# A change to a kernel

A Trainium2 kernel in raw Bass. Each change is traced through the code before it is run; then its result is given, and at the end why.

## The inputs

From the reference program:

~~~python
D_MODEL = 1024
BATCH = 1
SEQ = 1024
DEPTH = 1
CHUNK = 64
Q_BLOCK = 128
MEM_LEN = 256
EPS = 1e-6
MLA_HEADS = 4
MLA_Q_RANK = 256
MLA_KV_RANK = 128
MLA_NOPE = 64
MLA_ROPE = 32
MLA_V = 128
ROPE_THETA = 10000.0
FOX_HEADS = 4
FOX_DIM = 64
CHK_HEADS = 4
CHK_DIM = 64
CHK_LEFT = 8
BAND = (CHK_LEFT + 1) * CHUNK
REL_MAX = 128
REL_SIZE = (CHUNK - 1) + REL_MAX + 1
A_WIDTH = MLA_HEADS * MLA_V
B_WIDTH = FOX_HEADS * FOX_DIM
C_WIDTH = CHK_HEADS * CHK_DIM
MIX_WIDTH = A_WIDTH + B_WIDTH + C_WIDTH
IN_SIZES = (MLA_Q_RANK, MLA_KV_RANK, MLA_ROPE,
            B_WIDTH, B_WIDTH, B_WIDTH, FOX_HEADS,
            C_WIDTH, C_WIDTH, C_WIDTH)
IN_WIDTH = sum(IN_SIZES)
IN_SPLIT_POINTS = tuple(int(v) for v in np.cumsum(IN_SIZES)[:-1])
CROSS_HEADS = 4
CROSS_DIM = 128
CROSS_WIDTH = CROSS_HEADS * CROSS_DIM
FFN_HIDDEN = ((-(-(8 * D_MODEL) // 3) + 255) // 256) * 256
DEPTH_2 = 2
N_A = DEPTH_2 // 2
N_B = DEPTH_2 - N_A
EXPAND = 2
A_WIDTH_2 = EXPAND * D_MODEL
def setup_inputs(seed=0):
    out = dict(first_inputs(seed))
    for name, value in second_inputs(seed + 1).items():
        if name != "x":
            out[name + "_2"] = value
    return out
def setup_inputs(seed=0):
    import zlib
    import numpy as np
    out = dict(_drawn_inputs(seed))
    spreads = {}
    factors = {'norm_cross': 8.0,
     'norm_mem': 8.0,
     'norm_g_2': 4.283,
     'ada_b_2': 3.867,
     'a_scale_2': 3.146,
     'kv_norm_g_2': 8.0,
     'kv_ada_b_2': 8.0,
     'b_sinks_2': 50.548,
     'rel_bias_2': 3.385}
    for name, (base, spread) in spreads.items():
        noise = np.random.default_rng([zlib.crc32(name.encode()), seed]).standard_normal(out[name].shape)
        drawn = base * np.exp(spread * noise) if base else spread * noise
        out[name] = jnp.asarray(drawn.astype(out[name].dtype))
    for name, factor in factors.items():
        out[name] = (out[name] * factor).astype(out[name].dtype)
    return out
~~~

## The kernel

This version passes the check below. Parts that the changes do not touch are left out, as marked.

~~~python
from contextlib import ExitStack
import numpy as np
import concourse.bass as bass
from concourse import mybir
F32 = mybir.dt.float32
F32R = mybir.dt.float32r
BF16 = mybir.dt.bfloat16
ALU = mybir.AluOpType
ACT = mybir.ActivationFunctionType
AX = mybir.AxisListType
P = 128
D = 1024
T = 1024
NK = D // P
HALF = 512
QT = T // P
# ... lines 17 to 19 left out
HEADS = 4
NOPE, ROPE, MLA_DV = 64, 32, 128
HD = 64
FFN_TILES = 22
HID = 4
FFN_GROUPS = FFN_TILES // HID
FFN_REST = FFN_TILES - HID * FFN_GROUPS
POOL_GROUPS = 4
CHUNK = 64
CHK_SPAN = 640
# ... lines 30 to 42 left out
S_FFN = S_CO + 4
FFN_STRIPS = 3 * HID
S_FFN_FULL = S_FFN + 3 * FFN_REST
S_POOL = S_FFN + 3 * FFN_TILES
POOL_STRIPS = 14
S_KV = S_POOL + POOL_GROUPS * POOL_STRIPS
# ... lines 49 to 59 left out
C_ID, C_ONE, C_CNT, C_EPS = 0, P, 2 * P, 2 * P + 64
# ... lines 61 to 63 left out
def build(nc, dram, out):
    ctx = ExitStack()
    with ctx:
        def sem(name):
            return ctx.enter_context(nc.semaphore(name))
        def sb(name, shape, dt=F32):
            return ctx.enter_context(nc.sbuf_tensor(name, shape, dt))
        def shared(tensors):
            with ExitStack() as phase:
                return [phase.enter_context(nc.sbuf_tensor(n, s, d)) for n, s, d in tensors]
# ... lines 74 to 77 left out
        sink_row = sb("sink_row", [P, SWA_HEADS])
        ystat = sb("ystat", [P, 3, 24])
        adav = sb("adav", [P, 64])
# ... lines 81 to 86 stand in the diff
        split_lo = sb("split_lo", [P, 2, 8, P], F32R)
        ident, ones = cf[:, C_ID:C_ID + P], cf[:, C_ONE:C_ONE + P]
        eps, eps_squared = cf[:, C_EPS:C_EPS + 1], cf[:, C_EPS + 1:C_EPS + 2]
# ... lines 90 to 92 left out
        def col(name, i=0, n=1):
            return cols[:, COLS[name] + i:COLS[name] + i + n]
# ... lines 95 to 97 left out
        _, p1, pt1 = shared([("mla_qkv", [P, 3 * HEADS, T], F32), ("p1", [P, 4, HALF], F32), ("pt1", [P, 4, HALF], F32)])
# ... lines 99 to 102 left out
        xT = sb("xT", [P, NK, T])
        ytok = xT
        (mem_k, mem_v, vbc, chk_bias, aug_q, aug_k, sq, sq_sum, rms, fox_q, fox_k, chk_q, chk_k) = shared([
            ("mem_k", [P, HEADS, MEM], F32), ("mem_v", [P, 2, HALF], F32), ("vbc", [P, QT, HALF], F32),
            ("chk_bias", [P, HEADS, CHK_SPAN], F32), ("aug_q", [P, T], BF16), ("aug_k", [P, T], BF16),
            ("sq", [P, T], F32), ("sq_sum", [P, T], F32), ("rms", [P, T], F32),
            ("fox_q", [P, 2, T], F32), ("fox_k", [P, 2, T], F32), ("chk_q", [P, 2, T], F32),
            ("chk_k", [P, 2, T], F32)])
        (_, _, _, _, _, _, _, _, mem_raw, mem_hi, mem_lo) = shared([
            ("w1", [P, HEADS, MEM], F32), ("w2", [P, 2, HALF], F32), ("w3", [P, QT, HALF], F32),
            ("w4", [P, HEADS, CHK_SPAN], F32), ("w5", [P, 2, T], BF16),
            ("w6", [P, 2, HALF], F32), ("w7", [P, 2, HALF], F32), ("w8", [P, 2, HALF], F32),
            ("mem_raw", [P, NK, MEM], F32), ("mem_hi", [P, NK, MEM], F32R), ("mem_lo", [P, NK, MEM], F32R)])
        (_, _, cross_q, p2, pt2, osb2, sq2, sq_sum2, rms2) = shared([
            ("w9", [P, HEADS, MEM], F32), ("w10", [P, 2, HALF], F32), ("cross_q", [P, HEADS, T], F32),
            ("p2", [P, 4, MEM], F32), ("pt2", [P, 4, MEM], F32), ("osb2", [P, 2, HALF], F32),
            ("sq2", [P, T], F32), ("sq_sum2", [P, T], F32), ("rms2", [P, T], F32)])
# ... lines 120 to 128 stand in the diff
            ("pool_b", [P, T + 16], F32)])
        (swa_q, swa_z, swa_k, swa_v, osb3, gtmp) = shared([
            ("swa_q", [P, NK, T], F32), ("swa_z", [P, NK, T], F32), ("swa_k", [P, 2, T], F32),
            ("swa_v", [P, QT, P], F32), ("osb3", [P, HALF], F32), ("gtmp", [P, HALF], F32)])
        (sq5, sq_sum5, rms5, tmp5, out_sb) = shared([
            ("sq5", [P, T], F32), ("sq_sum5", [P, T], F32), ("rms5", [P, T], F32), ("tmp5", [P, 2, T], F32),
            ("out_sb", [P, NK, T], F32)])
        ps = ctx.enter_context(nc.psum_tensor("ps", [P, 8 * HALF], F32))
        def bank(b, n=HALF, at=0):
            return ps[:, b * HALF + at:b * HALF + at + n]
        def pair(p):
            return ps[:, 2 * p * HALF:2 * (p + 1) * HALF]
# ... lines 141 to 146 left out
        strip_done = [sem(f"strip_done{q}") for q in range(2)]
# ... lines 148 to 156 left out
        feat_evac, h_free = sem("feat_evac"), sem("h_free")
# ... lines 158 to 165 left out
        ffn_gate, ffn_silu, ffn_mul, ffn_done, ffn_hi, ffn_lo, ffn_tile, ffn_res = (sem(n) for n in (
            "ffn_gate", "ffn_silu", "ffn_mul", "ffn_done", "ffn_hi", "ffn_lo", "ffn_tile", "ffn_res"))
        cact_ready, ada_summed, ada_cols, ada_read, ada_ready = (sem(n) for n in (
            "cact_ready", "ada_summed", "ada_cols", "ada_read", "ada_ready"))
        ada_loaded = [sem(f"ada_loaded{r}") for r in range(3)]
        pool_pad, pool_u, pool_p, pool_phi, pool_plo, pool_sz = (sem(n) for n in (
            "pool_pad", "pool_u", "pool_p", "pool_phi", "pool_plo", "pool_sz"))
        pool_tile, pool_g, pool_yhi, pool_ylo, pool_res = (sem(n) for n in (
            "pool_tile", "pool_g", "pool_yhi", "pool_ylo", "pool_res"))
        kv_k, kv_vt, kv_turned, kv_v, bin_q, bin_z = (sem(n) for n in (
            "kv_k", "kv_vt", "kv_turned", "kv_v", "bin_q", "bin_z"))
# ... lines 177 to 182 stand in the diff
                eng.wait_ge(semaphore, value)
        def strip_split(eng, s, i=0, per=0):
            eng.wait_ge(split_ready[s % 2], s // 2 + 1 + (per // 2) * i)
        def strip_through(eng, s, i=0, per=0):
            eng.wait_ge(strip_done[s % 2], s // 2 + 1 + (per // 2) * i)
        def rows(ap):
            return ap.bitcast(F32)
# ... lines 190 to 204 stand in the diff
                act.wait_ge(n["sem"]["added"], n["added"] + k - 1)
            act.activation(n["sq"] if k else n["sq_sum"], n["src"](k), ACT.Square, scale=scale).then_inc(n["sem"]["squared"], 1)
        def norm_add(dve, n, k):
            dve.wait_ge(n["sem"]["squared"], n["squared"] + k + 1)
            if k >= 2:
                dve.wait_ge(n["sem"]["added"], n["added"] + k - 1)
            dve.tensor_tensor(n["sq_sum"], n["sq_sum"], n["sq"], ALU.add).then_inc(n["sem"]["added"], 1)
        def late_tiles(o):
            return [k for k in ((o - 1, o) if o == NK - 2 else (o - 1,)) if 0 < k and o < NK - 1]
        def norm_sum(pe, n):
            if n["nk"] > 1:
# ... lines 216 to 233 stand in the diff
            split_total["split"] += len(order)
            split_total["scaled"] += len(order) if norm else 0
            return p
        def split_high(act, p, k):
            i = p["at"][k]
            if p["norm"]:
                act.wait_ge(norm_scaled, p["scaled"] + i + 1)
                src = p["tmp"][:, i % 2, :]
                if p["shift"] is None:
                    ins = act.copy(p["hi"](k), src)
                else:
                    ins = act.activation(p["hi"](k), src, ACT.Identity, bias=p["shift"](k))
            else:
                ins = act.activation(p["hi"](k), p["src"](k), ACT.Copy, scale=p["gain"](k))
            ins.then_inc(norm_hi, 1)
        def split_scale(dve, p, k):
            i = p["at"][k]
            dve.wait_ge(norm_lo, p["split"] + i - 1)
            dve.scalar_tensor_tensor(out=p["tmp"][:, i % 2, :], in0=p["src"](k), scalar=p["gain"](k), in1=p["norm"]["rms"],
                                     op0=ALU.mult, op1=ALU.mult).then_inc(norm_scaled, 1)
        def split_low(dve, p, k):
            i = p["at"][k]
            dve.wait_ge(norm_hi, p["split"] + i + 1)
            hi = rows(p["hi"](k))
            if p["norm"]:
                dve.scalar_tensor_tensor(out=p["lo"](k), in0=p["tmp"][:, i % 2, :], scalar=p["shift"](k), in1=hi,
                                         op0=ALU.add, op1=ALU.subtract).then_inc(norm_lo, 1)
# ... lines 261 to 272 stand in the diff
        h_hi_tile, h_lo_tile = (lambda k: h_hi[:, k, :]), (lambda k: h_lo[:, k, :])
        in_order = list(range(NK))
        cross_order = [4, 5, 6, 0, 1, 2, 3, 7]
        def stat_pair(p):
            return ps[:, 2 * p * HALF:2 * (p + 1) * HALF]
        n_mix = norm_plan(x_tile, NK, sq[:, :], sq_sum[:, :], rms[:, :], stat_pair(3))
        n_cq = norm_plan(lambda k: mraw[:, k, :], 2, sq[:, :], sq_sum[:, :], sq_sum[:, :], stat_pair(2))
# ... lines 280 to 289 stand in the diff
        sp_ckv = split_plan([0], lambda k: mraw[:, 2, :], lambda k: kv_hi[:, :], lambda k: kv_lo[:, :], lambda k: ones[:, 0:1])
# ... lines 291 to 300 stand in the diff
            spans = [(a, min(a + HALF, width)) for a in range(0, width, HALF)]
            for j, (w, hi, lo) in enumerate(pieces):
                if before:
                    before(j)
                first, last = start and j == 0, stop and j == len(pieces) - 1
                w_hi, w_lo = split_hi[:, slot, w, :], split_lo[:, slot, w, :]
                for a, b in spans:
                    pe.matmul(acc[:, a:b], w_hi, hi[:, a:b], start=first, stop=False)
                    pe.matmul(acc[:, a:b], w_hi, lo[:, a:b], start=False, stop=False)
                for a, b in spans:
                    mm = pe.matmul(acc[:, a:b], w_lo, hi[:, a:b], start=False, stop=last)
                if free and j < len(pieces) - 1:
                    mm.then_inc(free, 1)
            return mm
        def product_values(pe, accs, slot, kk, hi, lo, first, last):
            w_hi = split_hi[:, slot, 4 * kk:4 * kk + 4, :].rearrange("p a n -> p (a n)")
            w_lo = split_lo[:, slot, 4 * kk:4 * kk + 4, :].rearrange("p a n -> p (a n)")
            for t, acc in enumerate(accs):
# ... lines 319 to 321 left out
                mm = pe.matmul(acc, lo[:, tok], w_hi, start=False, stop=last)
            return mm
# ... lines 324 to 329 stand in the diff
            "scored", "biased", "max_ready", "exp_done", "turned", "copied_dve", "copied_act", "weighted", "inverse", "normed",
            "sink_arg", "sink_exp", "o_turned", "o_mid", "o_hi", "o_lo")}
        attention_total = {s: 0 for s in attention_sem}
        def reached(eng, a, what, n):
            if n > 0:
                eng.wait_ge(a[what], a["base"][what] + n)
# ... lines 336 to 377 left out
        def batch_copied(eng, a, b):
            kind, n, _ = a["batches"][b]
# ... lines 380 to 452 left out
                dve.tensor_tensor_reduce(unit_probs(a, u), s, unit["bias"], 1.0, -3.0e38,
                                         ALU.add, ALU.max, rowmax[:, u:u + 1]).then_inc(a["biased"], 1)
# ... lines 455 to 461 left out
            def copy(u):
                for b, w, b0, nb in a["of_unit"][u]:
                    if a["batches"][b][0] == "dve":
                        reached(dve, a, "turned", w + 1)
                        reached(dve, a, "weighted", w - 3)
                        dve.tensor_copy(a["pt"][:, w % 4, 0:nb * P], bank(4 + b % 2, nb * P)).then_inc(a["copied_dve"], 1)
# ... lines 468 to 540 left out
            def copy(u):
                for b, w, b0, nb in a["of_unit"][u]:
                    if a["batches"][b][0] == "act":
                        reached(act, a, "turned", w + 1)
                        reached(act, a, "weighted", w - 3)
                        act.copy(a["pt"][:, w % 4, 0:nb * P], bank(4 + b % 2, nb * P)).then_inc(a["copied_act"], 1)
# ... lines 547 to 572 left out
        def unit(scores, n, values, bias=None, sink=None, sink_index=None):
# ... lines 574 to 719 left out
        def _(pool):
            def split(r, i=0):
# ... lines 722 to 725 left out
                pool.tensor_tensor(hi, raw[:, r, :], ones[:, 0:1].to_broadcast([P, D]), ALU.mult).then_inc(hi_split, 1)
                pool.wait_ge(hi_split, 2 * i + r + 1)
                pool.tensor_tensor(lo, raw[:, r, :], rows(hi), ALU.subtract).then_inc(split_ready[r], 1)
            pool.wait_ge(consts_in, 16 * 2)
            for r in range(2):
                split(r)
# ... lines 732 to 738 stand in the diff
        @block.tensor
        def _(pe):
            for j in range(4):
                s = S_MEMK + j
                strip_split(pe, s)
                product(pe, bank(j // 2, MEM, (j % 2) * MEM), s % 2,
                        [(k, mem_hi[:, k, :], mem_lo[:, k, :]) for k in range(NK)], MEM,
                        before=as_split(pe, sp_mem) if j == 0 else None).then_inc(strip_done[s % 2], 1)
# ... lines 747 to 880 left out
            def ffn_group(i, hid, first, ada):
                s0, per = (S_FFN, 0) if first else (S_FFN_FULL, FFN_STRIPS)
                g0, o0 = (0, 0) if first else (FFN_REST + HID * i, 8 + 8 * i)
                for j in range(hid):
# ... lines 885 to 889 left out
                    product(pe, pair(0), 0, h_pieces(cross_order) if first and j == 0 else all_h,
                            before=as_split(pe, sp_ffn) if first and j == 0 else None).then_inc(strip_done[0], 1)
# ... lines 892 to 900 left out
                def down(o, ks):
                    if first and o < 2:
                        pe.wait_ge(n_ffn["sem"]["root"], n_ffn["done"] + 1)
                    elif 0 in ks:
                        pe.wait_ge(ffn_res, o0 + o - 1)
                    return product(pe, pair(2 + o % 2), (2 * hid + o // tiles) % 2,
                                   [(hid * (o % tiles) + k, act_hi[:, k, :], act_lo[:, k, :]) for k in ks],
                                   before=(lambda j: pe.wait_ge(ffn_lo, g0 + ks[j] + 1)) if o == 0 else None,
                                   start=ks[0] == 0, stop=ks[-1] == hid - 1)
                every = list(range(hid))
                for o in range(8):
                    st = 2 * hid + o // tiles
# ... lines 913 to 931 left out
            ffn_group(0, FFN_REST, True, False)
# ... lines 933 to 962 stand in the diff
                    strip_split(pe, s0 + st, i, per)
                    for e in range(2):
                        pe.wait_ge(pool_sz, 4 * i + 2 * half + e + 1)
# ... lines 966 to 968 left out
                        mm.then_inc(strip_done[st % 2] if e else pool_tile, 1)
                for o in range(8):
                    st = 10 + o // 2
# ... lines 972 to 975 left out
                    else:
                        pe.wait_ge(pool_res, 8 * i + o - 1)
                    mm = product(pe, pair(o % 2), st % 2,
                                 [(4 * (o % 2) + k, y_hi[:, k, :], y_lo[:, k, :]) for k in range(4)],
                                 before=(lambda k: pe.wait_ge(pool_ylo, 4 * i + k + 1)) if o == 0 else None)
                    mm.then_inc(strip_done[st % 2] if o % 2 else pool_tile, 1)
# ... lines 982 to 998 stand in the diff
                    pe.wait_ge(bin_z, j - 3)
# ... lines 1000 to 1006 stand in the diff
                    mm.then_inc(kv_turned, 1)
            def swa_ready(eng, u):
                if u == 2:
                    eng.wait_ge(bin_q, 8)
                if u == 0:
                    eng.wait_ge(bin_q, 6)
                    eng.wait_ge(kv_k, 4)
                    eng.wait_ge(kv_v, 1)
            attention_pe(pe, att_swa, swa_ready)
            reached(pe, att_swa, "o_lo", 2 * QT)
            for j in range(8):
                s = S_BOUT + j
                strip_split(pe, s)
# ... lines 1020 to 1025 stand in the diff
            def link(ins):
                chain[0] += 1
# ... lines 1028 to 1060 left out
            act.wait_ge(n_mix["sem"]["squared"], n_mix["squared"] + NK)
# ... lines 1062 to 1073 left out
            act.wait_ge(n_cq["sem"]["added"], n_cq["added"] + 1)
# ... lines 1075 to 1148 left out
            def ffn_group(i, hid, first):
                g0 = 0 if first else FFN_REST + HID * i
                for j in range(hid):
                    act.wait_ge(ffn_gate, g0 + j + 1)
                    act.activation(gated[:, j % 2, :], gated[:, j % 2, :], ACT.Silu).then_inc(ffn_silu, 1)
                    act.wait_ge(ffn_done, g0 + j + 1)
                    act.copy(act_hi[:, j, :], gated[:, j % 2, :]).then_inc(ffn_hi, 1)
            ffn_group(0, FFN_REST, True)
            with act.Fori(0, FFN_GROUPS) as i:
                ffn_group(i, HID, False)
# ... lines 1159 to 1178 stand in the diff
                    act.copy(p_hi[:, j, :], (pool_b if g % 2 else pool_a)[:, 16:]).then_inc(pool_phi, 1)
# ... lines 1180 to 1185 stand in the diff
                    for e in range(2):
                        t = 2 * half + e
                        act.wait_ge(pool_g, 4 * g + t + 1)
                        act.copy(y_hi[:, t, :], (pool_a, pool_b)[e][:, 16:]).then_inc(pool_yhi, 1)
# ... lines 1190 to 1210 stand in the diff
            for j in range(8):
                strip_through(act, S_BIN + j)
                act.activation(swa_z[:, j, :], pair(j % 4), ACT.Silu).then_inc(bin_z, 1)
            for j in range(8):
                strip_through(act, S_BIN + 8 + j)
                act.mul(swa_q[:, j, :], pair(j % 4), HD ** -0.5).then_inc(bin_q, 1)
# ... lines 1217 to 1220 left out
            act.dma_start(xT[:, :, :].rearrange("p k t -> p (k t)"), x_spill_d).then_inc(x_again, 16)
            for k in range(NK):
                act.wait_ge(bout_res, k + 1)
# ... lines 1224 to 1229 stand in the diff
            for i, k in enumerate(POOL_OUT):
                act.wait_ge(out_pool, i + 1)
# ... lines 1232 to 1234 left out
        def _(dve):
# ... lines 1236 to 1285 left out
                dve.scalar_tensor_tensor(out=mraw[:, k, :], in0=mraw[:, k, :], scalar=gain, in1=n["rms"],
                                         op0=ALU.mult, op1=ALU.mult).then_inc(latent_scaled, 1)
# ... lines 1288 to 1381 left out
            link(dve.tensor_tensor(final_eps[:, :], col("final", 0, 8), col("final", 0, 8), ALU.mult))
# ... lines 1383 to 1392 left out
            def ffn_group(i, hid, first, ada, end=False):
                s0, per = (S_FFN, 0) if first else (S_FFN_FULL, FFN_STRIPS)
# ... lines 1395 to 1410 left out
                for o in range(8):
                    st = 2 * hid + o // tiles
# ... lines 1413 to 1417 left out
                    dve.tensor_tensor(xT[:, o, :], xT[:, o, :], pair(2 + o % 2), ALU.add).then_inc(ffn_res, 1)
                    if ada and o in (1, 3):
                        ada_add(i, 6 + o // 2)
                    if ada and o == 6:
# ... lines 1422 to 1429 stand in the diff
                ffn_group(i, HID, False, True)
            dve.wait_ge(ada_read, 4)
            for n, (name, at_scale) in enumerate((("g0", 8), ("g1", 32), ("kvg", 56))):
                ins = dve.scalar_tensor_tensor(out=gmod[:, n, :], in0=adav[:, at_scale:at_scale + 8], scalar=1.0,
# ... lines 1434 to 1453 stand in the diff
            for g, window in enumerate(POOL_WINDOWS):
                s0 = S_POOL + POOL_STRIPS * g
                for j in range(4):
                    dve.wait_ge(pool_u, 4 * g + j + 1)
                    src, dst = pool_a, pool_b
                    for level in range(g + 1):
                        d = 1 << level
                        link(dve.tensor_tensor(dst[:, 16:], src[:, 16:], src[:, 16 - d:16 + T - d], ALU.add))
                        src, dst = dst, src
                    link(dve.tensor_tensor(src[:, 16:32], src[:, 16:32], cf[:, C_CNT + 16 * g:C_CNT + 16 * g + 16], ALU.mult))
                    dve.scalar_tensor_tensor(out=dst[:, 16:], in0=src[:, 16:], scalar=1.0 / window, in1=pair(j % 2),
# ... lines 1465 to 1470 stand in the diff
                        if e == 0:
                            dve.wait_ge(pool_tile, 6 * g + half + 1)
                        else:
                            strip_through(dve, s0 + 6 + 3 * half)
                        dve.wait_ge(pool_sz, 4 * g + t + 1)
                        if e == 0:
                            dve.wait_ge(pool_ylo if half else pool_plo, 4 * g + (2 if half else 4))
# ... lines 1478 to 1484 left out
                for o in range(8):
                    if o % 2 == 0:
                        dve.wait_ge(pool_tile, 6 * g + 2 + o // 2 + 1)
                    else:
                        strip_through(dve, s0 + 10 + o // 2)
# ... lines 1490 to 1504 stand in the diff
            dve.wait_ge(late_in, 16 * 2)
            attention_dve(dve, att_swa, link)
            for j in range(8):
# ... lines 1508 to 1510 left out
                dve.scalar_tensor_tensor(out=xT[:, j, :], in0=pair(j % 2), scalar=adav[:, 40 + j:41 + j],
                                         in1=xT[:, j, :], op0=ALU.mult, op1=ALU.add).then_inc(bout_res, 1)
                for k in late_tiles(j):
# ... lines 1514 to 1520 stand in the diff
def _strip_tiles(w, tiles, k0, nk):
    parts = [w[(k0 + k) * P:(k0 + k + 1) * P, t * P:(t + 1) * P] for t in tiles for k in range(nk)]
# ... lines 1523 to 1526 left out
def _strips(v):
# ... lines 1528 to 1557 left out
    for g in range(POOL_GROUPS):
        wg = v["a_w_group_2"][0, g]
# ... lines 1560 to 1566 stand in the diff
    out += [_strip_tiles(v["b_w_out_2"][0], [t], 0, 8) for t in range(8)]
    assert len(out) == N_STRIPS
# ... lines 1569 to 1604 left out
    return dict(cf=cf, cb=cb, rope=rope, chk_one=chk_one, swa_one=swa_one, aug=aug)
def kernel(**inputs):
# ... lines 1607 to 1625 left out
    for name, a in arrays.items():
        dram[name] = nc.dram_tensor("in_" + name, a.shape, mybir.dt.from_np(a.dtype), kind="ExternalInput").ap()
# ... lines 1628 to 1633 left out
~~~

## The check

Each version is built for the chip and then run in the instruction-level simulator with its race detector on. The run must end, and the outputs must be finite and agree with the reference within bounds. A version can fail by a data race, a semaphore race, a deadlock, NaN or inf, wrong values, a read of memory that it has not written, or a refusal by the build. The simulator fills memory that was never written with NaN and refuses most reads of bytes that still belong to an earlier tile.

## Change 1, to the kernel above

~~~diff
--- before.py
+++ after.py
@@ -81,6 +81,9 @@
         gmod = sb("gmod", [P, 3, 8])
         cact = sb("cact", [P, 8])
         tok_rstd = sb("tok_rstd", [P, 2 + QT])
+        rcol = sb("rcol", [P, QT])
+        shift_pair = sb("shift_pair", [P, 2, NK, 2], F32R)
+        shift_out = sb("shift_out", [P, 2])
         final_eps = sb("final_eps", [P, 8])
         raw = sb("raw", [P, 2, D])
         split_hi = sb("split_hi", [P, 2, 8, P], F32R)
@@ -120,9 +123,10 @@
         (act_hi, act_lo, gated, ada_raw, ada_acc, rms3) = shared([
             ("act_hi", [P, HID, T], F32R), ("act_lo", [P, HID, T], F32R), ("gated", [P, 2, T], F32),
             ("ada_raw", [P, 3, 2 * D], F32), ("ada_acc", [P, 2 * D], F32), ("rms3", [P, T], F32)])
-        (_, sq3, sq_sum3, sq4, sq_sum4, rms4) = shared([
+        (_, sq3, sq_sum3, sq4, sq_sum4, rms4, rms_end) = shared([
             ("w11", [P, 2 * HID + 2, T], F32), ("sq3", [P, T], F32), ("sq_sum3", [P, T], F32),
-            ("sq4", [P, T], F32), ("sq_sum4", [P, T], F32), ("rms4", [P, T], F32)])
+            ("sq4", [P, T], F32), ("sq_sum4", [P, T], F32), ("rms4", [P, T], F32),
+            ("rms_end", [P, T], F32)])
         (p_hi, p_lo, y_hi, y_lo, sz, pool_a, pool_b) = shared([
             ("p_hi", [P, 4, T], F32R), ("p_lo", [P, 4, T], F32R), ("y_hi", [P, 4, T], F32R),
             ("y_lo", [P, 4, T], F32R), ("sz", [P, 2, T], F32), ("pool_a", [P, T + 16], F32),
@@ -177,6 +181,8 @@
         x_spilled, swa_in, x_again, bout_res, out_done = (sem(n) for n in (
             "x_spilled", "swa_in", "x_again", "bout_res", "out_done"))
         y_inv, final_sq, final_root, end1_done = (sem(n) for n in ("y_inv", "final_sq", "final_root", "end1_done"))
+        shift_hi, shift_split, shift_done, shift_read, unscaled_read = (sem(n) for n in (
+            "shift_hi", "shift_split", "shift_done", "shift_read", "unscaled_read"))
         out_scaled, out_dve, out_pool = sem("out_scaled"), sem("out_dve"), sem("out_pool")
         def need(eng, semaphore, value):
             if not isinstance(value, int) or value > 0:
@@ -190,15 +196,19 @@
         def lane(name):
             return {s: sem(f"{name}_{s}") for s in ("squared", "added", "summed", "root", "rstd")}
         norm_lanes = dict(a=lane("norm"), b=lane("norm_b"))
-        norm_counts = dict(a=dict(squared=0, added=0, done=0), b=dict(squared=0, added=0, done=0))
+        norm_spread_done, norm_rows = sem("norm_spread_done"), sem("norm_rows")
+        norm_counts = dict(spread=0, a=dict(squared=0, added=0, done=0, inverse=0), b=dict(squared=0, added=0, done=0, inverse=0))
         norm_scaled, norm_hi, norm_lo = sem("norm_scaled"), sem("norm_hi"), sem("norm_lo")
         split_total = dict(scaled=0, split=0)
-        def norm_plan(src, nk, sq, sq_sum, rms, stat, which="a", width=T):
+        def norm_plan(src, nk, sq, sq_sum, rms, stat, which="a", width=T, columns=None):
             c = norm_counts[which]
-            n = dict(src=src, nk=nk, sq=sq, sq_sum=sq_sum, rms=rms, stat=stat, width=width, sem=norm_lanes[which], **c)
+            n = dict(src=src, nk=nk, sq=sq, sq_sum=sq_sum, rms=rms, stat=stat, width=width, sem=norm_lanes[which],
+                     columns=columns, spread=norm_counts["spread"], **c)
+            norm_counts["spread"] += 1 if columns is not None else 0
             c["squared"] += nk
             c["added"] += nk - 1
             c["done"] += 1
+            c["inverse"] += 1 if columns is None else 2
             return n
         def norm_square(act, n, k, scale=1.0):
             if k >= 2:
@@ -216,18 +226,39 @@
                 pe.wait_ge(n["sem"]["added"], n["added"] + n["nk"] - 1)
             else:
                 pe.wait_ge(n["sem"]["squared"], n["squared"] + 1)
-            for a in range(0, T, HALF):
-                mm = pe.matmul(n["stat"][:, a:a + HALF], ones, n["sq_sum"][:, a:a + HALF], start=True, stop=True)
+            if n["columns"] is None:
+                for a in range(0, T, HALF):
+                    mm = pe.matmul(n["stat"][:, a:a + HALF], ones, n["sq_sum"][:, a:a + HALF], start=True, stop=True)
+            else:
+                for t in range(QT):
+                    mm = pe.matmul(n["columns"][:, t:t + 1], n["sq_sum"][:, t * P:(t + 1) * P], ones[:, 0:1], start=True, stop=True)
             mm.then_inc(n["sem"]["summed"], 1)
         def norm_root(act, n, floor=None):
             act.wait_ge(n["sem"]["summed"], n["done"] + 1)
-            act.activation(n["rms"], n["stat"], ACT.Sqrt, bias=eps if floor is None else floor, scale=1.0 / (n["nk"] * P))\
+            out, src = (n["rms"], n["stat"]) if n["columns"] is None else (rcol[:, :], n["columns"])
+            act.activation(out, src, ACT.Sqrt, bias=eps if floor is None else floor, scale=1.0 / (n["nk"] * P))\
                .then_inc(n["sem"]["root"], 1)
         def norm_inverse(dve, n):
             dve.wait_ge(n["sem"]["root"], n["done"] + 1)
-            dve.reciprocal(n["rms"], n["rms"]).then_inc(n["sem"]["rstd"], 1)
+            out = n["rms"] if n["columns"] is None else rcol[:, :]
+            dve.reciprocal(out, out).then_inc(n["sem"]["rstd"], 1)
+        def norm_diagonal(dve, n):
+            norm_rstd_ready(dve, n)
+            diag = n["sq"].rearrange("p (t c) -> p t c", c=P)
+            dve.tensor_tensor(diag, ident.unsqueeze(1).to_broadcast([P, QT, P]),
+                              rcol[:, :].unsqueeze(2).to_broadcast([P, QT, P]), ALU.mult).then_inc(n["sem"]["rstd"], 1)
+        def norm_spread(pe, n):
+            pe.wait_ge(n["sem"]["rstd"], n["inverse"] + 2)
+            for a in range(0, T, HALF):
+                mm = pe.matmul(n["stat"][:, a:a + HALF], ones, n["sq"][:, a:a + HALF], start=True, stop=True)
+            mm.then_inc(norm_spread_done, 1)
+        def norm_keep_rows(act, n):
+            act.wait_ge(norm_spread_done, n["spread"] + 1)
+            act.copy(n["rms"], n["stat"]).then_inc(norm_rows, 1)
+        def norm_rows_ready(eng, n):
+            eng.wait_ge(norm_rows, n["spread"] + 1)
         def norm_rstd_ready(eng, n):
-            eng.wait_ge(n["sem"]["rstd"], n["done"] + 1)
+            eng.wait_ge(n["sem"]["rstd"], n["inverse"] + 1)
         def split_plan(order, src, hi, lo, gain, shift=None, norm=None, tmp=None):
             p = dict(order=order, at={k: i for i, k in enumerate(order)}, src=src, hi=hi, lo=lo, gain=gain, shift=shift, norm=norm,
                      tmp=tmp, **split_total)
@@ -261,12 +292,13 @@
             else:
                 dve.scalar_tensor_tensor(out=p["lo"](k), in0=p["src"](k), scalar=p["gain"](k), in1=hi,
                                          op0=ALU.mult, op1=ALU.subtract).then_inc(norm_lo, 1)
-        def split_scaled(dve, p):
+        def split_scaled(dve, p, between=lambda i: None):
             split_scale(dve, p, p["order"][0])
             for i, k in enumerate(p["order"]):
                 if i + 1 < len(p["order"]):
                     split_scale(dve, p, p["order"][i + 1])
                 split_low(dve, p, k)
+                between(i)
         def split_there(eng, p, k=None):
             eng.wait_ge(norm_lo, p["split"] + (len(p["order"]) if k is None else p["at"][k] + 1))
         x_tile = lambda k: xT[:, k, :]
@@ -280,10 +312,10 @@
         n_ckv = norm_plan(lambda k: mraw[:, 2, :], 1, None, sq[:, :], sq[:, :], stat_pair(3))
         n_cross = norm_plan(x_tile, NK, sq2[:, :], sq_sum2[:, :], rms2[:, :], stat_pair(3))
         n_ffn = norm_plan(x_tile, NK, sq3[:, :], sq_sum3[:, :], rms3[:, :], stat_pair(3))
-        n_end1 = norm_plan(x_tile, NK, sq3[:, :], sq_sum3[:, :], rms3[:, :], stat_pair(0))
-        n_pool = norm_plan(x_tile, NK, sq4[:, :], sq_sum4[:, :], rms4[:, :], stat_pair(1), "b")
-        n_kv = norm_plan(x_tile, NK, sq5[:, :], sq_sum5[:, :], rms5[:, :], stat_pair(3))
-        n_fin = norm_plan(x_tile, NK, sq5[:, :], sq_sum5[:, :], rms5[:, :], stat_pair(3))
+        n_end1 = norm_plan(x_tile, NK, sq3[:, :], sq_sum3[:, :], rms_end[:, :], stat_pair(2))
+        n_pool = norm_plan(x_tile, NK, sq4[:, :], sq_sum4[:, :], rms4[:, :], stat_pair(3), "b", columns=bank(4, QT))
+        n_kv = norm_plan(x_tile, NK, sq5[:, :], sq_sum5[:, :], rms5[:, :], stat_pair(1), columns=bank(0, QT))
+        n_fin = norm_plan(x_tile, NK, sq5[:, :], sq_sum5[:, :], rms5[:, :], stat_pair(3), columns=bank(4, QT))
         sp_mem = split_plan(in_order, lambda k: mem_raw[:, k, :], lambda k: mem_hi[:, k, :], lambda k: mem_lo[:, k, :],
                             lambda k: col("mem", k))
         sp_mix = split_plan(in_order, x_tile, h_hi_tile, h_lo_tile, lambda k: col("mix", k))
@@ -291,10 +323,10 @@
         sp_cq = split_plan([0, 1], lambda k: mraw[:, k, :], lambda k: q_hi[:, k, :], lambda k: q_lo[:, k, :], lambda k: ones[:, 0:1])
         sp_cross = split_plan(in_order, x_tile, h_hi_tile, h_lo_tile, lambda k: col("cross", k))
         sp_ffn = split_plan(cross_order, x_tile, h_hi_tile, h_lo_tile, lambda k: col("ffn", k))
+        sp_gates = split_plan(in_order, x_tile, h_hi_tile, h_lo_tile, lambda k: gmod[:, 0, k:k + 1])
         sp_pool = split_plan(in_order, x_tile, h_hi_tile, h_lo_tile, lambda k: gmod[:, 0, k:k + 1],
                              lambda k: adav[:, k:k + 1], n_pool, gated)
-        sp_kv = split_plan(in_order, x_tile, h_hi_tile, h_lo_tile, lambda k: gmod[:, 2, k:k + 1],
-                           lambda k: adav[:, 48 + k:49 + k], n_kv, tmp5)
+        sp_kv = split_plan(in_order, x_tile, h_hi_tile, h_lo_tile, lambda k: gmod[:, 2, k:k + 1])
         sp_q = split_plan(in_order, x_tile, h_hi_tile, h_lo_tile, lambda k: gmod[:, 1, k:k + 1],
                           lambda k: adav[:, 24 + k:25 + k], n_kv, tmp5)
         def product(pe, acc, slot, pieces, width=T, before=None, free=None, start=True, stop=True):
@@ -324,6 +356,11 @@
         def h_pieces(order=range(NK)):
             return [(k, h_hi[:, k, :], h_lo[:, k, :]) for k in order]
         all_h = h_pieces()
+        def shift_columns(pe, acc, slot, n):
+            for k in range(NK):
+                pe.matmul(acc, split_hi[:, slot, k, :], shift_pair[:, n, k, :], start=k == 0, stop=False)
+                mm = pe.matmul(acc, split_lo[:, slot, k, :], shift_pair[:, n, k, :], start=False, stop=k == NK - 1)
+            return mm
         def as_split(pe, p):
             return lambda j: split_there(pe, p, p["order"][j])
         attention_sem = {s: sem(f"attention_{s}") for s in (
@@ -732,7 +769,7 @@
             with pool.Fori(1, N_STRIPS // 2) as i:
                 for r in range(2):
                     split(r, i)
-            norm_rstd_ready(pool, n_fin)
+            norm_rows_ready(pool, n_fin)
             pool.wait_ge(out_scaled, NK)
             for k in POOL_OUT:
                 pool.tensor_tensor(out_sb[:, k, :], out_sb[:, k, :], rms5[:, :], ALU.mult).then_inc(out_pool, 1)
@@ -933,30 +970,49 @@
             with pe.Fori(0, 4) as i:
                 ffn_group(i, HID, False, True)
             ffn_group(4, HID, False, False)
-            pe.wait_ge(ffn_mul, FFN_TILES)
-            norm_sum(pe, n_pool)
-            norm_sum(pe, n_end1)
             def pool_group(i):
                 s0, per = S_POOL, POOL_STRIPS
+                begin = isinstance(i, int)
+                if begin:
+                    pe.wait_ge(ffn_mul, FFN_TILES)
+                    pe.wait_ge(shift_split, 2)
+                    for e in range(2):
+                        def before(j):
+                            if e == 0:
+                                split_there(pe, sp_gates, j)
+                            if e == 0 and j == NK - 2:
+                                pe.wait_ge(ffn_res, 8 * (FFN_GROUPS + 1))
+                                norm_sum(pe, n_pool)
+                        strip_split(pe, s0 + e)
+                        product(pe, pair(e), e, all_h, before=before, free=h_free if e else None)
+                        if e:
+                            pe.wait_ge(n_pool["sem"]["root"], 1)
+                        shift_columns(pe, bank(5 - e, 2), e, 0).then_inc(strip_done[e], 1)
+                        if e == 0:
+                            norm_spread(pe, n_pool)
                 for j in range(4):
-                    strip_split(pe, s0 + j, i, per)
-                    begin = isinstance(i, int) and j == 0
-                    if begin:
-                        pe.wait_ge(n_end1["sem"]["root"], n_end1["done"] + 1)
-                        pe.wait_ge(n_pool["sem"]["root"], n_pool["done"] + 1)
+                    st = 2 + j if begin else j
+                    strip_split(pe, s0 + st, i, per)
+                    if begin and j < 2:
+                        pe.wait_ge(unscaled_read, j + 1)
                     elif j < 2:
-                        need(pe, pool_res, 8 * i - 1 + j)
+                        pe.wait_ge(pool_res, 8 * i - 1 + j)
                     else:
                         pe.wait_ge(pool_p, 4 * i + j - 1)
-                    product(pe, pair(j % 2), j % 2, all_h, before=as_split(pe, sp_pool) if begin else None)\
-                        .then_inc(strip_done[j % 2], 1)
+                    product(pe, pair(j % 2), st % 2, all_h, before=as_split(pe, sp_pool) if begin and j == 0 else None)\
+                        .then_inc(strip_done[st % 2], 1)
+                    if begin and j == 1:
+                        pe.wait_ge(shift_read, 2)
+                        norm_sum(pe, n_end1)
                 for half in range(2):
                     for e in range(2):
                         st = 4 + 3 * half + e
-                        strip_split(pe, s0 + st, i, per)
                         if half == 0:
                             pe.wait_ge(pool_p, 4 * i + 3 + e)
-                        else:
+                            if begin:
+                                continue
+                        strip_split(pe, s0 + st, i, per)
+                        if half:
                             pe.wait_ge(pool_g, 4 * i + 1 + e)
                         product(pe, pair(e), st % 2, all_h).then_inc(strip_done[st % 2], 1)
                     st = 6 + 3 * half
@@ -982,17 +1038,30 @@
             pool_group(0)
             with pe.Fori(1, POOL_GROUPS) as i:
                 pool_group(i)
-            norm_sum(pe, n_kv)
-            pe.wait_ge(pool_res, 8 * POOL_GROUPS)
             for e in range(2):
-                strip_split(pe, S_KV + e)
-                product(pe, pair(2 + e), (S_KV + e) % 2, all_h, before=None if e else as_split(pe, sp_kv),
-                        free=h_free if e else None).then_inc(strip_done[(S_KV + e) % 2], 1)
+                def before(j):
+                    if e == 0:
+                        split_there(pe, sp_kv, j)
+                    if e == 0 and j == NK - 2:
+                        pe.wait_ge(pool_res, 8 * POOL_GROUPS)
+                        norm_sum(pe, n_kv)
+                s = S_KV + e
+                strip_split(pe, s)
+                product(pe, pair(2 + e), s % 2, all_h, before=before, free=h_free if e else None)
+                if e:
+                    pe.wait_ge(n_kv["sem"]["root"], n_kv["done"] + 1)
+                shift_columns(pe, bank(1 - e, 2), s % 2, 1).then_inc(strip_done[s % 2], 1)
+                if e == 0:
+                    norm_spread(pe, n_kv)
             for j in range(16):
                 s = S_BIN + j
                 strip_split(pe, s)
-                if j == 2:
-                    pe.wait_ge(kv_k, 4)
+                if j == 0:
+                    pe.wait_ge(shift_read, 4)
+                elif j == 1:
+                    norm_rows_ready(pe, n_kv)
+                elif j == 2:
+                    pe.wait_ge(unscaled_read, 3)
                 elif j == 3:
                     pe.wait_ge(kv_v, 1)
                 elif 4 <= j < 12:
@@ -1000,7 +1069,7 @@
                 elif j >= 12:
                     pe.wait_ge(bin_q, j - 11)
                 product(pe, pair(j % 4), s % 2, all_h, before=None if j else as_split(pe, sp_q)).then_inc(strip_done[s % 2], 1)
-                if j == 0:
+                if j == 1:
                     pe.wait_ge(kv_vt, 1)
                     for t in range(QT):
                         mm = pe.transpose(bank(6 + t // 4, P, (t % 4) * P), swa_q[:, NK - 1, t * P:(t + 1) * P], ident)
@@ -1020,6 +1089,7 @@
                 need(pe, bout_res, j - 1)
                 product(pe, pair(j % 2), s % 2, all_h).then_inc(strip_done[s % 2], 1)
             norm_sum(pe, n_fin)
+            norm_spread(pe, n_fin)
         @block.scalar
         def _(act):
             chain = [0]
@@ -1159,20 +1229,32 @@
             act.wait_ge(final_sq, 1)
             act.activation(final_eps[:, :], final_eps[:, :], ACT.Sqrt).then_inc(final_root, 1)
             act.wait_ge(final_root, 1)
+            act.wait_ge(ada_ready, 1)
+            for n, c in ((0, 0), (1, 48)):
+                act.copy(shift_pair[:, n, :, 0], adav[:, c:c + NK]).then_inc(shift_hi, 1)
             act.wait_ge(ada_summed, 32)
             for k in range(NK):
                 act.wait_ge(ffn_res, 8 * FFN_GROUPS + k + 1)
                 norm_square(act, n_pool, k, scale=final_eps[:, k:k + 1])
+                split_high(act, sp_gates, k)
                 norm_square(act, n_end1, k)
             norm_root(act, n_pool, floor=eps_squared)
+            norm_keep_rows(act, n_pool)
+            for k in range(NK):
+                if k < NK - 1:
+                    act.wait_ge(h_free, NK - 1 + 3 + k + 1)
+                else:
+                    strip_through(act, S_POOL + 1)
+                split_high(act, sp_pool, k)
+            for e in range(2):
+                act.wait_ge(unscaled_read, e + 1)
+                act.wait_ge(shift_read, e + 1)
+                act.activation(sz[:, e, :], sz[:, e, :], ACT.Silu, bias=shift_out[:, e:e + 1]).then_inc(pool_sz, 1)
             norm_root(act, n_end1)
-            act.wait_ge(ada_ready, 1)
-            for k in range(NK):
-                split_high(act, sp_pool, k)
             act.wait_ge(pool_pad, 2)
             for g in range(POOL_GROUPS):
                 for j in range(4):
-                    strip_through(act, S_POOL + POOL_STRIPS * g + j)
+                    strip_through(act, S_POOL + POOL_STRIPS * g + (j if g else 2 + j))
                     need(act, pool_plo if j else pool_ylo, 4 * g + j)
                     act.copy(pool_a[:, 16:], pair(j % 2)).then_inc(pool_u, 1)
                     act.wait_ge(pool_p, 4 * g + j + 1)
@@ -1180,6 +1262,8 @@
                 for half in range(2):
                     for e in range(2):
                         t = 2 * half + e
+                        if g == 0 and half == 0:
+                            continue
                         strip_through(act, S_POOL + POOL_STRIPS * g + 4 + 3 * half + e)
                         need(act, pool_g, 4 * g + t - 1)
                         act.activation(sz[:, e, :], pair(e), ACT.Silu).then_inc(pool_sz, 1)
@@ -1190,21 +1274,27 @@
             for k in range(NK):
                 act.wait_ge(pool_res, 8 * (POOL_GROUPS - 1) + k + 1)
                 norm_square(act, n_kv, k)
+                split_high(act, sp_kv, k)
             norm_root(act, n_kv)
-            for k in range(NK):
-                split_high(act, sp_kv, k)
+            norm_keep_rows(act, n_kv)
             for k in range(NK):
                 if k < NK - 1:
-                    act.wait_ge(h_free, NK - 1 + 3 + k + 1)
+                    act.wait_ge(h_free, 2 * (NK - 1) + 3 + k + 1)
                 else:
                     strip_through(act, S_KV + 1)
                 split_high(act, sp_q, k)
             split_there(act, sp_q)
             act.dma_start(x_spill_d, xT[:, :, :].rearrange("p k t -> p (k t)")).then_inc(x_spilled, 16)
-            strip_through(act, S_KV)
-            for kv in range(2):
-                for e in range(2):
-                    act.copy(swa_k[HD * e:HD * e + HD, kv, :], pair(2)[HD * kv:HD * kv + HD, :]).then_inc(kv_k, 1)
+            act.wait_ge(shift_read, 4)
+            for e in (2, 3):
+                act.wait_ge(unscaled_read, e + 1)
+                if e == 2:
+                    for kv in range(2):
+                        for r in range(2):
+                            act.activation(swa_k[HD * r:HD * r + HD, kv, :], swa_q[HD * kv:HD * kv + HD, NK - 2, :], ACT.Identity,
+                                           bias=shift_out[HD * kv:HD * kv + HD, 0:1]).then_inc(kv_k, 1)
+                else:
+                    act.activation(swa_q[:, NK - 1, :], swa_q[:, NK - 1, :], ACT.Identity, bias=shift_out[:, 1:2]).then_inc(kv_vt, 1)
             act.wait_ge(x_spilled, 16)
             act.dma_start(swa_bias[:, :, :], bass.AP(swa_vec_d.tensor, P - 1, [[SWA_VEC - 1, P], [P * SWA_VEC, SWA_HEADS], [1, 2 * P]]))\
                .then_inc(swa_in, 16)
@@ -1224,6 +1314,7 @@
                 norm_square(act, n_fin, k)
                 act.activation(out_sb[:, k, :], xT[:, k, :], ACT.Copy, scale=col("final2", k)).then_inc(out_scaled, 1)
             norm_root(act, n_fin)
+            norm_keep_rows(act, n_fin)
             for i in range(NK - len(POOL_OUT)):
                 act.wait_ge(out_dve, i + 1)
                 act.dma_start(out[:, i, :], out_sb[:, i, :]).then_inc(out_done, 16)
@@ -1422,8 +1513,11 @@
                         dve.wait_ge(ada_cols, i + 1)
                         dve.tensor_tensor(adav[:, bass.ds(i * 16, 16)], bank(0, 16), cols[:, bass.ds(i * 16 + COLS["adab"], 16)], ALU.add)\
                            .then_inc(ada_read, 1)
+                    if end and o == 1:
+                        split_low(dve, sp_gates, 0)
                     for k in late_tiles(o) if end else ():
                         norm_add(dve, n_pool, k)
+                        split_low(dve, sp_gates, k)
                         norm_add(dve, n_end1, k)
             ffn_group(0, FFN_REST, True, False)
             with dve.Fori(0, 4) as i:
@@ -1434,20 +1528,28 @@
                                                in1=col(name, 0, 8), op0=ALU.add, op1=ALU.mult)
                 link(ins)
             dve.tensor_tensor(gmod[:, 0, :], gmod[:, 0, :], col("final", 0, 8), ALU.mult).then_inc(ada_ready, 1)
+            dve.wait_ge(ada_ready, 1)
+            for n, c in ((0, 0), (1, 48)):
+                dve.wait_ge(shift_hi, n + 1)
+                dve.tensor_tensor(shift_pair[:, n, :, 1], adav[:, c:c + NK], rows(shift_pair[:, n, :, 0]), ALU.subtract).then_inc(shift_split, 1)
             ffn_group(4, HID, False, False, end=True)
             norm_add(dve, n_pool, NK - 1)
+            split_low(dve, sp_gates, NK - 1)
             norm_add(dve, n_end1, NK - 1)
             norm_inverse(dve, n_pool)
-            norm_rstd_ready(dve, n_pool)
-            dve.wait_ge(ada_ready, 1)
-            split_scaled(dve, sp_pool)
-            norm_inverse(dve, n_end1)
-            norm_rstd_ready(dve, n_end1)
-            split_there(dve, sp_pool)
-            for k in range(NK):
-                dve.scalar_tensor_tensor(out=xT[:, k, :], in0=xT[:, k, :], scalar=col("final", k), in1=rms3[:, :],
-                                         op0=ALU.mult, op1=ALU.mult).then_inc(end1_done, 1)
-            dve.wait_ge(end1_done, NK)
+            norm_diagonal(dve, n_pool)
+            norm_rows_ready(dve, n_pool)
+            def unscaled(src, dst, rms, shift):
+                e = shift[0]
+                dve.tensor_tensor(dst, src, rms, ALU.mult).then_inc(unscaled_read, 1)
+                dve.tensor_reduce(shift_out[:, e:e + 1], shift[1], AX.X, ALU.add).then_inc(shift_read, 1)
+            def gate_tile(i):
+                if i == 1:
+                    strip_through(dve, S_POOL)
+                    unscaled(pair(0), sz[:, 0, :], rms4[:, :], (0, bank(5, 2)))
+            split_scaled(dve, sp_pool, gate_tile)
+            strip_through(dve, S_POOL + 1)
+            unscaled(pair(1), sz[:, 1, :], rms4[:, :], (1, bank(4, 2)))
             dve.memset(pool_a[:, 0:16], 0.0).then_inc(pool_pad, 1)
             dve.memset(pool_b[:, 0:16], 0.0).then_inc(pool_pad, 1)
             dve.wait_ge(pool_pad, 2)
@@ -1465,6 +1567,13 @@
                                              op0=ALU.mult, op1=ALU.subtract).then_inc(pool_p, 1)
                     dve.wait_ge(pool_phi, 4 * g + j + 1)
                     dve.tensor_tensor(p_lo[:, j, :], dst[:, 16:], rows(p_hi[:, j, :]), ALU.subtract).then_inc(pool_plo, 1)
+                if g == 0:
+                    norm_inverse(dve, n_end1)
+                    norm_rstd_ready(dve, n_end1)
+                    for k in range(NK):
+                        dve.scalar_tensor_tensor(out=xT[:, k, :], in0=xT[:, k, :], scalar=col("final", k), in1=rms_end[:, :],
+                                                 op0=ALU.mult, op1=ALU.mult).then_inc(end1_done, 1)
+                    dve.wait_ge(end1_done, NK)
                 for half in range(2):
                     for e in range(2):
                         t = 2 * half + e
@@ -1490,15 +1599,23 @@
                     need(dve, pool_res, 8 * g + o - 7)
                     dve.scalar_tensor_tensor(out=xT[:, o, :], in0=pair(o % 2), scalar=adav[:, 16 + o:17 + o],
                                              in1=xT[:, o, :], op0=ALU.mult, op1=ALU.add).then_inc(pool_res, 1)
+                    if g == POOL_GROUPS - 1 and o == 1:
+                        split_low(dve, sp_kv, 0)
                     for k in late_tiles(o) if g == POOL_GROUPS - 1 else ():
                         norm_add(dve, n_kv, k)
+                        split_low(dve, sp_kv, k)
             norm_add(dve, n_kv, NK - 1)
+            split_low(dve, sp_kv, NK - 1)
             norm_inverse(dve, n_kv)
-            norm_rstd_ready(dve, n_kv)
-            split_scaled(dve, sp_kv)
-            split_scaled(dve, sp_q)
+            norm_diagonal(dve, n_kv)
+            norm_rows_ready(dve, n_kv)
+            def key_tile(i):
+                if i == 1:
+                    strip_through(dve, S_KV)
+                    unscaled(pair(2), swa_q[:, NK - 2, :], rms5[:, :], (0, bank(1, 2)))
+            split_scaled(dve, sp_q, key_tile)
             strip_through(dve, S_KV + 1)
-            dve.tensor_copy(swa_q[:, NK - 1, :], pair(3)).then_inc(kv_vt, 1)
+            unscaled(pair(3), swa_q[:, NK - 1, :], rms5[:, :], (1, bank(0, 2)))
             dve.wait_ge(kv_turned, 1)
             dve.tensor_copy(swa_v[:, :, :].rearrange("p t n -> p (t n)"), pair(3)).then_inc(kv_v, 1)
             dve.wait_ge(swa_in, 16)
@@ -1514,7 +1631,8 @@
                     norm_add(dve, n_fin, k)
             norm_add(dve, n_fin, NK - 1)
             norm_inverse(dve, n_fin)
-            norm_rstd_ready(dve, n_fin)
+            norm_diagonal(dve, n_fin)
+            norm_rows_ready(dve, n_fin)
             dve.wait_ge(out_scaled, NK)
             for k in range(NK - len(POOL_OUT)):
                 dve.tensor_tensor(out_sb[:, k, :], out_sb[:, k, :], rms5[:, :], ALU.mult).then_inc(out_dve, 1)
@@ -1560,7 +1678,7 @@
         u = [_strip_tiles(a_in, [4 * g + j], 0, 8) for j in range(4)]
         z = [_strip_tiles(a_in, [16 + 4 * g + j], 0, 8) for j in range(4)]
         gg = [_strip_tiles(wg, [2 * j, 2 * j + 1], 0, 4) for j in range(2)]
-        out += u + z[0:2] + gg[0:1] + z[2:4] + gg[1:2]
+        out += (u + z[0:2] if g else z[0:2] + u) + gg[0:1] + z[2:4] + gg[1:2]
         out += [_strip_tiles(a_out, [2 * o, 2 * o + 1], 4 * g, 4) for o in range(4)]
     out += [_strip_tiles(v["w_kv_2"], [t], 0, 8) for t in range(2)]
     out += [_strip_tiles(v["b_w_in_2"][0], [t], 0, 8) for t in list(range(8, 16)) + list(range(8))]
~~~

### Trace

**Step 1. The hunks, in order.**
- Allocations: `rcol`, `shift_pair` (F32R), `shift_out`; `rms_end` in the w11 overlay.
- Semaphores: `shift_hi`, `shift_split`, `shift_done`, `shift_read`, `unscaled_read`, `norm_spread_done`, `norm_rows`.
- Norm helpers: optional `columns` form, with `norm_diagonal`, `norm_spread`, `norm_keep_rows`; `rstd` is counted by `inverse`.
- `split_scaled` gains `between`. `n_end1` moves to pair 2, `n_pool` to bank 4 and pair 3, `n_kv` to bank 0 and pair 1, `n_fin` to bank 4 and pair 3. `sp_gates` is new; `sp_kv` becomes unscaled.
- `shift_columns` added. GpSimd waits on `norm_rows`.
- PE: group 0 of the pool starts with two gate strips on unscaled h; keys and values likewise.
- ACT: `shift_hi` copies, `sp_gates` highs, biased Silu, biased keys and values.
- DVE: `shift_split` before the last FFN group, `split_low` inside it, `unscaled`, and the end1 scaling moved into g == 0.
- Host: strip order of group 0.

**Step 2. The column norm's arithmetic.** `norm_sum` with `columns` gives out[m, t] = sum over p of sq_sum[p, 128t+m], eight one-column matmuls in one bank. Each `start=True` clears only has_written bits, not data, as the Trainium skill's PSUM page says, so earlier columns keep their values. `norm_diagonal` writes ident[p, c]·rcol[p, t], and the ones matmul returns rcol[c, t] on every row. The layout agrees. `inverse` equals the old `done` in lane a up to `n_kv`, and `n_fin` starts two above `n_kv`'s base, as `c["inverse"] += 1 if columns is None else 2` gives.

**Step 3. Does the overlay hold for `rms_end`?** In units of T words, w11 fills 0–10, sq3 10, sq_sum3 11, sq4 12, sq_sum4 13, rms4 14, rms_end 15. `y_lo` covers 12–16 and `y_hi` 8–12. The end1 scaling reads `rms_end` and waits `end1_done` before the DVE reaches the halves of g == 0 that lead to `y_hi` and `y_lo`. `ada_raw` covers 10–16, and ACT waits `ada_summed` 32 before squaring. No overlap in time.

**Step 4. Shift operands.** Who writes `shift_pair` before PE reads it? ACT writes column 0 with `act.copy(shift_pair[:, n, :, 0], adav[:, c:c + NK]).then_inc(shift_hi, 1)`, the DVE writes column 1 with `.then_inc(shift_split, 1)`, and PE waits `shift_split` 2. The writer of every byte is named. `adav` is complete at `ada_ready`, which ACT and the DVE both await. What remains is whether those waits can be reached on each queue.

**Step 5. The DVE's queue around `shift_hi`.** The order as printed is:
- `ffn_group(0, FFN_REST, True, False)`
- `with dve.Fori(0, 4)`: groups 0 to 3
- gmod, then `ada_ready` 1
- `dve.wait_ge(shift_hi, n + 1)` for n = 0, 1
- `ffn_group(4, HID, False, False, end=True)`

FFN_GROUPS = 22 // 4 = 5 and FFN_REST = 2. So before the `shift_hi` wait the DVE has served 2 + 4·4 = 18 FFN tiles; tiles 19 to 22 come after it.

**Step 6. ACT's queue around the same semaphore.** The order is `ffn_group(0, FFN_REST, True)`, then `with act.Fori(0, FFN_GROUPS) as i: ffn_group(i, HID, False)`. Directly after come the lines of the hunk: the `final_sq` and `final_root` pair, `act.wait_ge(ada_ready, 1)`, and only then the copies that increment `shift_hi`. The Fori runs i = 0 to 4, so i = 4 precedes the copies.

At i = 4, g0 = 2 + 16 = 18. For j = 0 ACT executes `act.wait_ge(ffn_gate, 19)`, the Silu on `gated`, then `act.wait_ge(ffn_done, 19)`; the last trip waits for 22.

**Step 7. Can anyone but the DVE raise `ffn_gate` and `ffn_done` past 18?** The DVE lines that should do so (1395–1410) are left out, so the question goes to the other engines. `gated` is in SBUF and holds values derived from the PSUM gate and up products. PE cannot write SBUF. GpSimd cannot access PSUM, and its stream shows strip splits and final scalings. ACT's group body is printed in full: it increments only `ffn_silu` and `ffn_hi`. A DMA cannot read PSUM. The multiply that `ffn_done` stands for is therefore DVE work, and for tiles 19 to 22 it lies in `ffn_group(4, ...)`, behind the `shift_hi` wait.

Even were `ffn_gate` raised by PE, `ffn_done` 19 would still need the DVE's multiply.

**Step 8. The cycle followed through.** The DVE stands at `shift_hi` ≥ 1 with the value 0. ACT stands at i = 4, j = 0, awaiting `ffn_gate` or `ffn_done` ≥ 19 with the value 18. Neither queue skips ahead: the Trainium skill gives ScalarE and VectorE strict FIFO queues. PE goes no further than its own waits on `ffn_lo` for those tiles, and never reaches `pe.wait_ge(shift_split, 2)` past `ffn_mul` 22. No other line increments `shift_hi`; only the two copies do.

**Step 9. Could the first versions of the waits already be satisfied?** `shift_hi` is a fresh semaphore and is waited on at 1 and 2. `ada_ready` is raised by the DVE before the stop, so it is not the obstacle; the obstacle is ACT's place in its own program.

**Step 10. The remaining places, briefly.** Gate strips: `unscaled_read` 1 and 2 guard pairs 0 and 1; `shift_read` 2 guards banks 5 and 4 before `norm_sum(pe, n_end1)`. `n_pool`'s root is awaited before bank 4 is overwritten at e = 1. `sp_pool` highs wait `h_free` 10 + k + 1, released by the e = 1 product, and `sp_q` uses 17 + k + 1, matching the added seven increments. The host order z0, z1, u0 to u3, gg agrees with `st = 2 + j` and `S_POOL + 2 + j`. No fault appears in these.

**Step 11. Weighing.** The wait of step 5 blocks on every schedule and comes before any of the new pool or key work. The operands seen (F32R pairs of width 2, one PSUM input per VectorE instruction) give no reason for a refusal. The forecast is a hang during the last FFN group, with the DVE waiting on `shift_hi` and ACT waiting on the DVE.

Verdict before the run: it deadlocks (chance of passing: 4 in 100).

### Result

The version deadlocked.

~~~text
DeadlockException: Deadlock detected!
simulate(): machine quiescent with 45 timeline(s) still parked — deadlock:
  core 0 I-11023: parked on SemWait { wait: SyncWait { sync_type: semaphore, id: 158, ant_name: Some("ffn_gate"), wait_mode: sem_ge_reg, wait_value: None, wait_reg: Some("Activation_tmp_11020") }, receive_overhead_ns: 8 }
  core 0 I-13392: parked on SemWait { wait: SyncWait { sync_type: semaphore, id: 200, ant_name: Some("shift_hi"), wait_mode: sem_ge_imm, wait_value: Some(1), wait_reg: None }, receive_overhead_ns: 7 }
  core 0 I-15160: parked on SemWait { wait: SyncWait { sync_type: semaphore, id: 103, ant_name: Some("split_ready0"), wait_mode: sem_ge_reg, wait_value: None, wait_reg: Some("SP_SP___fori_331_i_snap_334") }, receive_overhead_ns: 0 }
  core 0 I-376: parked on SemWait { wait: SyncWait { sync_type: semaphore, id: 105, ant_name: Some("strip_done0"), wait_mode: sem_ge_reg, wait_value: None, wait_reg: Some("Pool_Pool___fori_365_i_snap_368") }, receive_overhead_ns: 35 }
  core 0 I-5415: parked on SemWait { wait: SyncWait { sync_type: semaphore, id: 158, ant_name: Some("ffn_gate"), wait_mode: sem_ge_imm, wait_value: Some(19), wait_reg: None }, receive_overhead_ns: 29 }
[cut]
~~~

## Trying a fix

Steps 5 to 8 found this: `shift_hi` ≥ 1 is the DVE's wait, `ffn_gate` ≥ 19 likely PE's, and the register wait on `ffn_gate` ACT's. The message is cut. The split must follow the last FFN group on the DVE, before `norm_inverse` can wait for PE.

~~~diff
--- before.py
+++ after.py
@@ -1530,8 +1530,8 @@
             dve.tensor_tensor(gmod[:, 0, :], gmod[:, 0, :], col("final", 0, 8), ALU.mult).then_inc(ada_ready, 1)
             dve.wait_ge(ada_ready, 1)
+            ffn_group(4, HID, False, False, end=True)
             for n, c in ((0, 0), (1, 48)):
                 dve.wait_ge(shift_hi, n + 1)
                 dve.tensor_tensor(shift_pair[:, n, :, 1], adav[:, c:c + NK], rows(shift_pair[:, n, :, 0]), ALU.subtract).then_inc(shift_split, 1)
-            ffn_group(4, HID, False, False, end=True)
             norm_add(dve, n_pool, NK - 1)
             split_low(dve, sp_gates, NK - 1)
~~~

The DVE now serves tiles 19 to 22 first, so ACT can leave its loop and write both `shift_hi` copies. PE waits for `shift_split` 2 only after its FFN work, and the DVE supplies it before waiting for the pool norm's root. The `ada_ready` wait stays ahead of the early `sp_gates` splits. No count or space changes; a fault in the pool or key work that the hang hid remains the main risk. Chance of passing: 82 in 100.

The patched version passed the check.

The run bears out the forecast: the hang is gone and no hidden fault showed (the patched version was not run on a chip). "Must follow the last FFN group" is too strong: ACT's last trip needs `ffn_done` 22, not that group's output tiles. The patch cures the hang but over-orders: PE waits for `shift_split` before any gate product, losing its overlap with those tiles. The split could stand under `if end and o == 1:`, ahead of its `split_low`; this was not run, and it rests on the left-out DVE lines raising `ffn_done` to 22 ahead of the output loop.

## Why change 1 failed

The rule comes from the code: a wait must not precede, on its own queue, work that its signaller needs before it can signal. The Trainium skill calls ScalarE and VectorE strict FIFO, so a chip would hang too (not run). Before the change the DVE went from raising `ada_ready` straight into its last FFN group, with no wait between the two for anything that ACT does only after its FFN loop.

The trace in hindsight. The forecast of the hang was right, and by the real cause. Steps 5, 6 and 8 decided it, and they hold.

Step 7 inferred by ruling out the other engines, since the DVE's lines are left out, that the DVE does the multiply behind `ffn_done`. The message fits: `ffn_gate` stays short of 19 while the `shift_hi` wait is parked.

Step 10's 10 and 17 recount correctly. The trace named no second fault, and the run of the patched version showed none.

To carry over. When a change makes two engines hand data back and forth around a loop they already share, count the loop trips each has finished at the new wait, and check that the signaller's increment is not placed after trips that need the waiting engine's later work.
